# A change to a kernel

A Trainium2 kernel in raw Bass. Each change is traced through the code before it is run; then its result is given, and at the end why.

## The inputs

From the reference program:

~~~python
D_MODEL = 1024
BATCH = 1
SEQ = 512
DEPTH = 1
GDN_HEADS = 4
GDN_HEAD_DIM = 128
GDN_WIDTH = GDN_HEADS * GDN_HEAD_DIM
CONV_WIDTH = 4
CHUNK = 64
SWA_HEADS = 8
SWA_HEAD_DIM = 64
SWA_WIDTH = SWA_HEADS * SWA_HEAD_DIM
DILATED_CONFIGS = ((128, 1), (512, 4), (2048, 16))
BAND_BLOCK = 128
MIX_WIDTH = GDN_WIDTH + SWA_WIDTH
IN_SIZES = (3 * GDN_WIDTH, GDN_WIDTH, GDN_HEADS, GDN_HEADS, SWA_WIDTH, SWA_WIDTH, SWA_WIDTH)
IN_COLS = sum(IN_SIZES)
IN_SPLITS = tuple(int(c) for c in np.cumsum(IN_SIZES)[:-1])
D_FF = 2816
FFN_CONV_WIDTH = 3
RMS_EPS = 1e-6
L2_EPS = 1e-6
SSM_GROUP = 16
SSM_STATE = 64
SSM_WIDTH = D_MODEL // 2
SSM_GROUPS = SSM_WIDTH // SSM_GROUP
HEAD_DIM = 64
N_HEADS = D_MODEL // HEAD_DIM
N_KV = N_HEADS // 4
HPG = N_HEADS // N_KV
ATTN_WIDTH = N_HEADS * HEAD_DIM
KV_WIDTH = N_KV * HEAD_DIM
CMP_BLOCK = 32
CMP_STRIDE = 16
CMP_HIDDEN = 4 * HEAD_DIM
SLC_BLOCK = 64
SLC_TOPK = 16
WINDOW = 512
Q_CHUNK = 64
FORCED_SCORE = 1e4
N_GROUPS = 4
EPS = 1e-6
def setup_inputs(seed=0):
    out = dict(first_inputs(seed))
    for name, value in second_inputs(seed + 1).items():
        if name != "x":
            out[name + "_2"] = value
    return out
def setup_inputs(seed=0):
    import zlib
    import numpy as np
    out = dict(_drawn_inputs(seed))
    spreads = {}
    factors = {'ln1': 2.932,
     'gdn_norm': 5.278,
     'ln2': 3.687,
     'ada_b_2': 3.891,
     'norm1_g_2': 8.0,
     'ssm_lam_re_2': 8.0,
     'ssm_lam_im_2': 5.3,
     'ssm_log_dt_2': 5.835,
     'ssm_b_re_2': 7.019,
     'ssm_b_im_2': 7.405,
     'ssm_c_re_2': 8.0,
     'ssm_c_im_2': 7.351,
     'nsa_cmp_pos_2': 8.0,
     'norm2_g_2': 3.656,
     'moe_b_group_2': 8.0,
     'moe_b_expert_2': 8.0,
     'final_g_2': 2.786}
    for name, (base, spread) in spreads.items():
        noise = np.random.default_rng([zlib.crc32(name.encode()), seed]).standard_normal(out[name].shape)
        drawn = base * np.exp(spread * noise) if base else spread * noise
        out[name] = __import__('jax').numpy.asarray(drawn.astype(out[name].dtype))
    for name, factor in factors.items():
        out[name] = (out[name] * factor).astype(out[name].dtype)
    return out
~~~

## The kernel

This version passes the check below. Parts that the changes do not touch are left out, as marked.

~~~python
import math
from contextlib import ExitStack
from dataclasses import dataclass
import numpy as np
import concourse.bass as bass
from concourse import mybir
F32 = mybir.dt.float32
ALU = mybir.AluOpType
ACT = mybir.ActivationFunctionType
AX = mybir.AxisListType.X
NEG = -1e30
U32 = mybir.dt.uint32
F32R = mybir.dt.float32r
NSLOT = 4
NEXP = 32
NDYN = 16
NPAIR = NEXP // 2
# ... lines 18 to 24 left out
    at, n = {}, 0
    for name, *shape in items:
        w = int(np.prod(shape))
        at[name] = (n, shape)
# ... lines 29 to 76 left out
    def up(self, name, *key, by=1):
        self.n[name] = self.n.get(name, 0) + by
        self.value[(name, *key)] = self.n[name]
        return self.sem(name), by
    def at(self, name, *key):
        return self.sem(name), 1 if self.counted is None else self.counted[0][(name, *key)]
    def bank_now(self, *key):
        return self.ps[:, self.place[key], :]
    def bank(self, *key):
        return self.ps[:, 0 if self.counted is None else self.counted[1][key], :]
class Chain:
    def __init__(self, e, s, name):
        self.e, self.s, self.name = e, s, name
    def __call__(self, ins, *key):
        sem, by = self.s.up(self.name, *key)
        ins.then_inc(sem, by)
        self.e.wait_ge(sem, self.s.n[self.name])
# ... lines 94 to 97 left out
        self.held = set()
        self.next = {}
    def take(self, key, *until, hold=False, among=tuple(range(8))):
        turn = self.next.get(among, 0)
        while among[turn] in self.held:
            turn = (turn + 1) % len(among)
        b = among[turn]
        self.next[among] = (turn + 1) % len(among)
        for sig in self.out[b]:
            self.pe.wait_ge(*self.s.at(*sig))
        self.out[b] = until
        self.s.place[key] = b
        if hold:
            self.held.add(b)
        return self.ps[:, b, :]
    def drop(self, key):
        self.held.discard(self.s.place[key])
class Memory:
    def __init__(self, nc, ctx):
        self.nc, self.ctx, self.n = nc, ctx, 0
        self.A = ctx.enter_context(nc.sbuf_tensor("arena", [128, BASE], F32))
        self.PS = ctx.enter_context(nc.psum_tensor("banks", [128, 8, 512], F32))
        dram = lambda name, rows: nc.dram_tensor(name, (rows, 1024), F32, kind="Internal").ap()
        self.xs_d, self.xb_d, self.y_d = dram("xs_rows", 512), dram("x_rows", 512), dram("y_rows", 1024)
        self.ring = [self.at(SLOT * i, SLOT) for i in range(NSLOT)]
# ... lines 123 to 125 left out
        hx, units = self.upper(upper, "hx", [128, 2, 8, 512], F32R), self.upper(upper, "units", [128, 4, 2, 512], F32R)
        self.hx = {"in": hx}
        self.units = {"in": units}
# ... lines 129 to 158 left out
    def at(self, o, *shape):
        n = math.prod(shape)
        if o < BASE:
            assert o + n <= BASE, (o, n)
            ap = self.A[:, o:o + n]
        else:
            ap = self.plain[:, o - self.plain_at:o - self.plain_at + n]
        if len(shape) == 2:
            ap = ap.rearrange("p (a b) -> p a b", a=shape[0])
        elif len(shape) == 3:
            ap = ap.rearrange("p (a b c) -> p a b c", a=shape[0], b=shape[1])
        return ap
# ... lines 171 to 178 left out
    def common(self):
# ... lines 180 to 189 left out
        self.C = {n: part(self.col, COLS_AT, n) for n, *_ in COLS_ITEMS}
        self.ident, self.ones = self.K["ident"], self.K["ones"]
# ... lines 192 to 198 stand in the diff
        p = self.pbase
        self.yT = self.new(8, 512)
# ... lines 201 to 244 left out
    def ffn_views(self):
        self.top = p = self.pbase
        self.act = self.new(22, 512)
        self.x = self.new(4, 1024)
        self.xs1 = self.at(p + 4096, 4, 1024)
# ... lines 250 to 264 stand in the diff
        self.qT = self.attT = self.new(8, 512)
        self.nsa_more = [self.new(512) for _ in range(3)]
# ... lines 267 to 279 left out
        self.ng_tmp = self.at(p + 2048, 512)
# ... lines 281 to 311 left out
        self.t1, self.t2, self.sc = [self.at(p + 2048 + 512 * i, 512) for i in range(3)]
# ... lines 313 to 319 left out
        self.x4 = self.at(xo, 4, 1024)
# ... lines 321 to 327 left out
    def moe_views(self):
# ... lines 329 to 333 left out
        self.go, self.ge = new(4, 4), new(4, 4)
# ... lines 335 to 352 left out
        self.top = BASE
        self.gud = new(4096)
# ... lines 355 to 360 stand in the diff
        self.xTd = self.cst[:, c + 1024:c + 2048].rearrange("p (k n) -> p k n", k=8)
        self.sgbd = self.cst[:, c + 2048:c + 2304]
def flat2(ap):
    return [ap[:, 2 * i:2 * i + 2, :].rearrange("p a b -> p (a b)") for i in range(2)]
# ... lines 365 to 372 left out
H4 = [slice(128 * h, 128 * h + 128) for h in range(4)]
H64 = [slice(0, 64), slice(64, 128)]
def H128(i):
    return slice(128 * i, 128 * i + 128)
# ... lines 377 to 395 left out
class Plan:
    def __init__(self, m, I):
        self.chunks, self.ring, self.unit, self.step_of = {}, {}, {}, {}
# ... lines 399 to 403 left out
        for n in range(2):
            self.load(f"w_out{n}", I["w_out"][n], 1 + n)
        self.turn = 3
        for c in range(11):
# ... lines 408 to 418 stand in the diff
            self.load(f"cmp{kv}", I["cmp_w1"][kv])
        self.load("glu", I["glu"])
        self.load("ssm_wo", I["ssm_wo"])
# ... lines 422 to 434 left out
        for n in range(2):
            self.add(Chunk(f"w_out{n}", f"w_out{n}", w8(r(f"w_out{n}")), 8, "mid", True, m.yT))
        for c in range(11):
            self.add(Chunk(f"gu{c}", f"gu{c}", w8(r(f"gu{c}")), 8, "mid", False, lo="VG"))
        for n in range(2):
# ... lines 440 to 446 stand in the diff
        w = r("glu")[:, 0:2048].rearrange("p (k n) -> p k n", k=4)
        self.add(Chunk("glu", "glu", w, 4, "late", False, m.uT, (("merge_act", "gelu"),)))
        for c in range(2):
            self.add(Chunk(f"w2_{6 + c}", f"w2_{6 + c}", w8(r(f"w2_{6 + c}")), 8, "late", False))
# ... lines 451 to 459 left out
    def load(self, name, src, slot=None):
        if slot is None:
            slot = self.turn
            self.turn = (slot + 1) % NSLOT
        self.ring[name] = (slot, src)
    def units_of(self, part):
        return sum(p == part for p, _ in self.step_of)
    def add(self, c):
        c.acc = c.acc or c.name
        self.chunks[c.name] = c
# ... lines 470 to 474 left out
    def narrow(self, name, part):
        u = self.units_of(part)
        self.unit[name] = u
        self.step_of[part, u] = ("narrow", name)
# ... lines 479 to 512 left out
def act_program(nc, m, s, p, I):
    a, at, up = nc.scalar, s.at, s.up
    K, C = m.K, m.C
    func = a.activation
    def copy(dst, src, scale=1.0):
        return func(dst, src, ACT.Copy, scale=scale)
    def fence(i):
        a.drain().then_inc(*up("fence_act", i))
        a.wait_ge(*at("fence_pe", i))
        a.wait_ge(*at("fence_dve", i))
        a.wait_ge(*at("fence_pool", i))
    def rms(n, x, junk):
        for t in (0, 2):
            if n == "ln1":
                a.wait_ge(*at(f"x_in{t}"))
            if t:
                a.wait_ge(*at("norm_act", "sq", n, 0))
            func(junk, x[:, t, :], ACT.Square, accum_out=m.ss[:, t:t + 1]).then_inc(*up("norm_act", "sq", n, t))
        root(n, m.r4, m.rs_tmp[:, 0:4])
    def root(n, r, mean):
        a.wait_ge(*at("norm_dve", "mean", n))
        func(r, mean, ACT.Sqrt).then_inc(*up("norm_act", "root", n))
    def to_hx(n, part, scale, tmps):
        for f in range(8):
            hi = m.hx[part][:, 0, f, :]
            if tmps is None:
                a.wait_ge(*at("norm_pe", "xt", n, f))
                copy(hi, s.bank("hx", n, f), scale[:, f:f + 1]).then_inc(*up("norm_act", "hi", n, f))
            else:
                a.wait_ge(*at("norm_dve", "copied", n, f))
                copy(hi, tmps[f % 4]).then_inc(*up("norm_act", "hi", n, f))
    def hi_of(c, k, kind, src):
        u = p.unit[c.name, k, kind]
# ... lines 546 to 564 stand in the diff
            a.wait_ge(*at("gemm_pe", *p.step_of[part, u - 4]))
        copy(m.units[part][:, u % 4, 0, 0:8 * n], w.rearrange("p k n -> p (k n)")).then_inc(*up("gemm_act", "nhi", name))
    def item(name, i):
        c = p.chunks[name]
        b = s.bank(c.acc, i)
        if name in GU:
            f = 2 * int(name[2:]) + i % 2
            if i < 2:
                a.wait_ge(*at("gemm_pe", "step", name, c.kn - 1))
                if f >= 2:
                    a.wait_ge(*at("gemm_dve", "fconv", f - 2, 2))
                copy(m.fpad[f % 2][:, 2:514], b).then_inc(*up("gemm_act", "fpad", f))
# ... lines 577 to 602 left out
        elif name == "w2_2":
            dst = (m.kc2, m.vc2)[i // 2]
# ... lines 605 to 621 left out
    def attention(kind, np_, branches, P, T, st, dst):
        nu = 8 * np_
        for i in range(nu + 14):
            j = i - 3
            if 0 <= j < nu:
# ... lines 627 to 629 left out
                func(P[j % 6][:, 0:n], P[j % 6][:, 0:n], ACT.Exp, bias=st[:, 0, j:j + 1], scale=-1.0,
                     accum_out=st[:, 1, c:c + 1]).then_inc(*up(kind + "_act", "exp", j))
# ... lines 632 to 658 left out
    def ssm():
        for f in range(4):
            for step in range(28):
# ... lines 662 to 688 left out
                if step in (23, 25):
                    h = step // 2 - 11
                    a.wait_ge(*at("ssm_pe", "y", f, h))
                    copy(m.Yt[0:64, :, 4 * h:4 * h + 4, :].rearrange("p j g o -> p g j o"),
                         s.bank("ssm", "y", f, h)[0:64, :].rearrange("p (g j o) -> p g j o", g=4, j=8)
                         ).then_inc(*up("ssm_act", "y", f, h))
# ... lines 695 to 700 stand in the diff
    rms("ln1", m.x0, m.junk0[0])
    a.wait_ge(*at("dma_col"))
    to_hx("ln1", "in", C["ln1"], None)
    for c, name in enumerate(WIN):
# ... lines 705 to 714 left out
    ch = Chain(a, s, "gdn_act")
    def squares(t):
        for i in range(2):
            a.wait_ge(*at("gdn_dve", "qkv", t, i))
            for h in range(4):
                func(m.gjunk[8 * t + 4 * i + h], (m.qt, m.kt)[i][:, t, H4[h]], ACT.Square,
                     accum_out=g[:, 6 + i, 4 * t + h:4 * t + h + 1]).then_inc(*up("gdn_act", "sq", t, i, h))
# ... lines 722 to 728 left out
    ch(func(G3(11), G3(11), ACT.Exp, scale=-1.0))
# ... lines 730 to 740 left out
        for n, dst in enumerate((m.KT, m.BT, m.QT, m.DT)):
# ... lines 742 to 764 left out
    for c in range(8):
        t, rows = c // 2, H64[c % 2]
        a.wait_ge(*at("gdn_pe", "o", c))
        copy(m.O[rows, t, :], s.bank("gdn", "o", c)[rows, :]).then_inc(*up("gdn_act", "O", c))
        if c % 2:
            a.wait_ge(*at("gdn_act", "O", c))
            for h in range(4):
                func(m.Y[:, t, H4[h]], m.O[:, t, H4[h]], ACT.Square,
                     accum_out=g[:, 1, 4 * t + h:4 * t + h + 1]).then_inc(*up("gdn_act", "osq", t, h))
    root("go", g[:, 1, :], m.rs_tmp[:, 0:16])
    for f in (0, 2):
        a.wait_ge(*at("gdn_pe", "yT", f))
        copy(m.yT[:, f, :], s.bank("gdn", "yT", f), C["gdn"][:, 0:1]).then_inc(*up("gdn_act", "yT", f))
# ... lines 778 to 806 stand in the diff
         ACT.Sigmoid).then_inc(*up("gemm_act", "rows", "wng"))
    for i in range(4):
        item("w2_5", i)
    fence(13)
    a.dma_start(m.sb.rearrange("p a g i -> p (a g i)"), I["ssm_bc"]).then_inc(*up("dma_ssm", by=16))
# ... lines 812 to 886 left out
    for i in range(NPAIR):
# ... lines 888 to 892 left out
        if i % 2:
            a.wait_ge(*at("moe_pe", "gud", i))
            if d:
                a.wait_ge(*at("moe_pe", "aTd", d - 1))
# ... lines 897 to 903 left out
        rows_out("dn", i, out_of(i))
        if i % 2 == 0 and i:
# ... lines 906 to 921 stand in the diff
    tt, ts, stt = v.tensor_tensor, v.tensor_scalar, v.scalar_tensor_tensor
    SUB, ADD, MUL = ALU.subtract, ALU.add, ALU.mult
    RND, INV2PI = 12582912.0, 0.15915494309189535
    def fence(i):
        v.drain().then_inc(*up("fence_dve", i))
        v.wait_ge(*at("fence_pe", i))
        v.wait_ge(*at("fence_act", i))
        v.wait_ge(*at("fence_pool", i))
    def rms(n, x, junk):
        for t in (1, 3):
            if n == "ln1":
                v.wait_ge(*at(f"x_in{t}"))
            if t == 3:
                v.wait_ge(*at("norm_dve", "sq", n, 1))
            v.tensor_tensor_reduce(junk, x[:, t, :], x[:, t, :], 1.0, 0.0, MUL, ADD,
                                   m.ss[:, t:t + 1]).then_inc(*up("norm_dve", "sq", n, t))
        v.wait_ge(*at("norm_act", "sq", n, 2))
        rstd(n, m.r4, m.ss, 1024.0)
# ... lines 940 to 949 stand in the diff
        ch(tt(q, q, mean, MUL))
        ch(ts(q, q, -0.5, 1.5, MUL, ADD))
        ch(tt(r, r, q, MUL), "rstd", n)
    def scale_rows(n, dst, x):
        for t in (0, 2):
            ts(dst[:, t, :], x[:, t, :], m.r4[:, t:t + 1], None, MUL).then_inc(*up("norm_dve", "scaled", n, t))
    def to_hx(n, part, scale, bias, tmps):
        def lo(f):
            v.wait_ge(*at("norm_act", "hi", n, f))
            tt(m.hx[part][:, 1, f, :], tmps[f % 4], m.hx[part][:, 0, f, :].bitcast(F32),
               SUB).then_inc(*up("norm_dve", "lo", n, f))
        for f in range(8):
            b = s.bank("hx", n, f)
            if tmps is None:
                v.wait_ge(*at("norm_act", "hi", n, f))
                stt(m.hx[part][:, 1, f, :], b, scale[:, f:f + 1], m.hx[part][:, 0, f, :].bitcast(F32), MUL,
                    SUB).then_inc(*up("norm_dve", "lo", n, f))
            else:
                v.wait_ge(*at("norm_pe", "xt", n, f))
                if f >= 4 and f % 2:
                    v.wait_ge(*at("norm_pool", "lo", n, f - 4))
# ... lines 971 to 976 stand in the diff
        U = m.units[c.part]
        tt(U[:, u % 4, 1, :], src, U[:, u % 4, 0, :].bitcast(F32), SUB).then_inc(*up("gemm_dve", "lo", c.part, u))
    def gemm(name, before=None, between=None):
        c = p.chunks[name]
        for k in range(c.kn):
            if c.lo[k % 2] == "V":
# ... lines 983 to 989 stand in the diff
                between(k)
    def narrow(name, n, w, part, tmp):
        u = p.unit[name] % 4
        U = m.units[part]
        v.wait_ge(*at("gemm_act", "nhi", name))
        tt(U[:, u, 1, 0:8 * n], w.rearrange("p k n -> p (k n)"), U[:, u, 0, 0:8 * n].bitcast(F32),
           SUB).then_inc(*up("gemm_dve", "nlo", name))
        v.wait_ge(*at("gemm_pe", "narrow", name))
        v.tensor_copy(tmp[0:n, :], s.bank("narrow", name)[0:n, :]).then_inc(*up("gemm_dve", "narrow", name))
    def item(name, i):
# ... lines 1000 to 1032 left out
        elif name in ("w_in5", "w2_3"):
            dst, key = (m.kbT, "kb") if name == "w_in5" else (m.kTs, "kt2")
            v.wait_ge(*at(*done))
            v.tensor_copy(dst[:, i, :], b).then_inc(*up("gemm_dve", key, i))
        elif name.startswith(("w_out", "down")):
            n = int(c.acc[-1])
            x = m.x4 if name.startswith("w_out2") else m.x
            dst = x[:, i, n * 512:(n + 1) * 512]
# ... lines 1041 to 1049 left out
                v.tensor_copy(m.qT[:, f, :], b).then_inc(*up("gemm_dve", "q2", f))
        elif name == "w2_2":
            dst = (m.kc2, m.vc2)[i // 2]
# ... lines 1053 to 1059 left out
                v.tensor_copy(m.uT[:, i, :], b).then_inc(*up("gemm_dve", "u2", i))
# ... lines 1061 to 1098 left out
        ch = Chain(v, s, "swa_dve")
# ... lines 1100 to 1108 left out
        ch = Chain(v, s, "nsa_dve")
# ... lines 1110 to 1118 left out
        ch = Chain(v, s, "ssm_dve")
# ... lines 1120 to 1137 left out
        ch = Chain(v, s, "ssm_dve")
# ... lines 1139 to 1147 left out
        ch = Chain(v, s, "ssm_dve")
# ... lines 1149 to 1182 left out
        ch = Chain(v, s, "ssm_dve")
# ... lines 1184 to 1250 left out
        ins = v.memset(m.cpad[i][:, 0:3], 0.0)
# ... lines 1252 to 1254 left out
    for c, name in enumerate(WIN):
        def between(k):
            if c >= 3 and k in (0, 6):
                swa_table(2 * c - 6 + k // 6)
# ... lines 1259 to 1266 left out
    ch = Chain(v, s, "gdn_dve")
# ... lines 1268 to 1270 left out
        for i, dst in enumerate((m.qt, m.kt)):
# ... lines 1272 to 1283 left out
        ins = ts(m.gm[:, :, c, :], G3(1), K["blk"][:, 64 * c:64 * c + 1], None, MUL)
# ... lines 1285 to 1307 left out
        for n, (src, fi) in enumerate(((m.kt, 7), (m.kt, 8), (m.qt, 6))):
# ... lines 1309 to 1355 left out
    for f in (1, 3):
        v.wait_ge(*at("gdn_pe", "yT", f))
        ts(m.yT[:, f, :], s.bank("gdn", "yT", f), C["gdn"][:, 0:1], None, MUL).then_inc(*up("gdn_dve", "yT", f))
    fence(9)
# ... lines 1360 to 1372 stand in the diff
    v.wait_ge(*at("norm_dve", "fpads"))
    v.wait_ge(*at("ada_act"))
    def ada(c, ks):
        slot = p.ring[f"ada{c}"][0]
        ac, w = m.ada_acc[c % 2], w8(m.ring[slot])
        for k in ks:
            if k == 0:
                v.wait_ge(*at(f"ring{slot}", f"ada{c}"))
# ... lines 1381 to 1386 left out
            ins.then_inc(*up("gemm_dve", *(("ada", c) if k == 7 else ("ada_step", c, k))))
    def ada_add(c):
        v.wait_ge(*at("ada_pe", c))
        tt(m.mod[:, 4 * c:4 * c + 4], s.bank("ada", c)[:, 0:4], C["adab"][:, 4 * c:4 * c + 4],
           ADD).then_inc(*up("gemm_dve", "mod", c))
    for c, name in enumerate(GU):
        def between(k):
            if c and k >= 4:
# ... lines 1395 to 1430 stand in the diff
    fence(13)
    v.memset(m.kcT, 0.0).then_inc(*up("cmp_dve", "kc0"))
# ... lines 1433 to 1457 left out
    ch = Chain(v, s, "cmp_dve")
# ... lines 1459 to 1538 left out
    for i in range(NPAIR):
# ... lines 1540 to 1546 left out
        if i >= 2:
            v.wait_ge(*at("moe_pe", "dn", i - 2, 1))
# ... lines 1549 to 1555 left out
            rows_out("dnd", d - 1, more_of(d - 1))
    rows_out("dnd", NPAIR // 2 - 1, NBLK - 1)
# ... lines 1558 to 1573 stand in the diff
    SUB, ADD, MUL = ALU.subtract, ALU.add, ALU.mult
    RND = 12582912.0
    ch = Chain(v, s, "route")
    R = lambda i: m.rt[:, i, :]
    lg, go, ge, el, oh = m.lg, m.go, m.ge, m.el, m.oh
# ... lines 1579 to 1596 left out
    ch(stt(el, oh[0], NEG, el, MUL, ADD))
    first_max(el, 8, R(3), oh[1], m.mk)
    ch(tt(R(4), R(3), R(2), SUB), "esub")
    v.wait_ge(*at("route_act", "eexp"))
# ... lines 1601 to 1607 stand in the diff
        for t in range(4):
            ch(tt(mk2[k][:, t, :].rearrange("p (g e) -> p g e", g=4), bc(go[:, t, :].unsqueeze(2), 4, 8),
# ... lines 1610 to 1631 left out
        for src, dst in ((blk, bk), (pos, ik)):
# ... lines 1633 to 1668 left out
def pool_program(nc, m, s, p, I):
    g, at, up = nc.gpsimd, s.at, s.up
    K = m.K
    tt, ts = g.tensor_tensor, g.tensor_scalar
    SUB, ADD, MUL = ALU.subtract, ALU.add, ALU.mult
    def fence(i):
        g.drain().then_inc(*up("fence_pool", i))
        g.wait_ge(*at("fence_pe", i))
        g.wait_ge(*at("fence_act", i))
        g.wait_ge(*at("fence_dve", i))
    fill = Chain(g, s, "fill_pool")
    def scale_rows(n, dst, x):
        g.wait_ge(*at("norm_dve", "rstd", n))
        for t in (1, 3):
            ts(dst[:, t, :], x[:, t, :], m.r4[:, t:t + 1], None, MUL).then_inc(*up("norm_pool", "scaled", n, t))
    def to_hx(n, tmps):
        for f in range(1, 8, 2):
            g.wait_ge(*at("norm_act", "hi", n, f))
            tt(m.hx["mid"][:, 1, f, :], tmps[f % 4], m.hx["mid"][:, 0, f, :].bitcast(F32),
               SUB).then_inc(*up("norm_pool", "lo", n, f))
    def gemm(name):
        c = p.chunks[name]
        U = m.units[c.part]
        for k in range(1, c.kn, 2):
            u = p.unit[name, k, "w"]
            g.wait_ge(*at("gemm_act", "hi", c.part, u))
            tt(U[:, u % 4, 1, :], c.w[:, k, :], U[:, u % 4, 0, :].bitcast(F32),
               SUB).then_inc(*up("gemm_pool", "lo", c.part, u))
    def attention():
        for n in range(16):
            pr = n // 2
            dst = m.att[:, :, H128(pr)].rearrange("p t (a d) -> p t a d", a=2)
# ... lines 1701 to 1728 left out
                tt(hv(m.Kd[:, t, :]), hv(m.kt[:, t, :]), fac(10, t), MUL).then_inc(*up("gdn_pool", "Kd", t))
    for t in range(4):
# ... lines 1731 to 1744 stand in the diff
    fill(g.memset(m.T, 0.0), "T")
    fill(g.memset(m.Hb[:, :, 0:1], 0.0), "Hb")
    attention()
    fence(16)
    for c in range(2):
        for i in range(4):
            g.wait_ge(*at("gemm_dve", "ms", c, i))
            dst = m.mT[:, 4 * c + i, :]
            tt(dst, dst, m.tm1[i], ADD).then_inc(*up("gemm_pool", "mT", c, i))
# ... lines 1754 to 1758 left out
        ins = g.memset(ap, 0.0)
# ... lines 1760 to 1811 left out
ITEMS = {8: {2: (0,), 3: (1,), 4: (2,), 5: (3,)}, 6: {1: (0,), 2: (1,), 3: (2,), 4: (3,)}, 4: {1: (0,), 2: (1,), 3: (2, 3)}}
WIN = [f"w_in{c}" for c in range(7)]
GU = [f"gu{c}" for c in range(11)]
DOWN = [f"down{n}{i}" for n in range(2) for i in range(3)]
W2 = [f"w2_{c}" for c in range(6)]
MERGE = ["glu", "w2_6", "w2_8", "nsa_wo0", "ssm_wo0", "w2_7", "w2_9", "nsa_wo1", "ssm_wo1"]
def pe_program(nc, m, s, p):
    pe, at, up = nc.tensor, s.at, s.up
    K, C, ident, ones = m.K, m.C, m.ident, m.ones
    banks = Banks(pe, s, m.PS)
    take, drop = banks.take, banks.drop
    def tp(o, i, rows=128):
        return pe.transpose(o, i, ident[0:rows, 0:rows])
# ... lines 1825 to 1829 left out
    def fence(i):
        pe.drain().then_inc(*up("fence_pe", i))
        pe.wait_ge(*at("fence_act", i))
        pe.wait_ge(*at("fence_dve", i))
        pe.wait_ge(*at("fence_pool", i))
    def to_hx(n, src, biased):
        for f in range(8):
            b = take(("hx", n, f), ("norm_dve", "copied" if biased else "lo", n, f))
            if f == 0:
                pe.wait_ge(*at("norm_dve", "scaled", n, 2))
                pe.wait_ge(*at("norm_pool", "scaled", n, 3))
# ... lines 1841 to 1852 stand in the diff
            for i in range(4):
# ... lines 1854 to 1859 stand in the diff
            if c.act is None:
                wait_hx(hx[0], k, hx[1])
                ah, al = m.hx[hx[2]][:, 0, k, :], m.hx[hx[2]][:, 1, k, :]
            else:
                au = p.unit[name, k, "a"]
                pe.wait_ge(*at("gemm_dve", "lo", c.part, au))
# ... lines 1866 to 1876 left out
    def narrow(name, n, tmp, hx):
        U, u = m.units[p_part[name]], p.unit[name] % 4
        H = m.hx[hx[2]]
        hi, lo = U[:, u, 0, 0:8 * n], U[:, u, 1, 0:8 * n]
# ... lines 1881 to 1932 left out
        def bank(key, *until):
            return take(("ssm", *key), until, among=(7,))
# ... lines 1935 to 2092 left out
    for c in range(8):
        t, o = c // 2, 64 * (c % 2)
        rows = slice(o, o + 64)
        sc = [slice(128 * h + o, 128 * h + o + 64) for h in range(4)]
# ... lines 2097 to 2115 left out
    for f in range(4):
        b = take(("gdn", "yT", f), (("gdn_act", "gdn_dve")[f % 2], "yT", f))
        for t in range(4):
            if f == 0:
                pe.wait_ge(*at("gdn_dve", "on", t))
            ins = tp(b[:, H4[t]], m.O[:, t, H4[f]])
        ins.then_inc(*up("gdn_pe", "yT", f))
# ... lines 2123 to 2151 stand in the diff
        w = m.ring[slot].rearrange("p (k n) -> p k n", k=16)
        src = (m.kc2, m.vc2)[kv]
        pe.wait_ge(*at(f"ring{slot}", f"cmp{kv}"))
# ... lines 2155 to 2205 left out
        cmp_pv(t - 1)
    cmp_pv(3)
    fence(15)
# ... lines 2209 to 2215 stand in the diff
    fence(17)
    to_hx("n2", m.xs5, True)
# ... lines 2218 to 2224 left out
    group(b[:, 128:160], [(ones, m.mks[:, t, :]) for t in range(4)]).then_inc(*up("route_pe", "pos"))
# ... lines 2226 to 2247 left out
    def down(key, aT, w, i, n_out):
# ... lines 2249 to 2306 left out
def sp_program(nc, m, s, p, I, out):
    sp, at, up = nc.sync, s.at, s.up
    before = {}
    def fence(i):
        sp.wait_ge(*at("fence_pe", i))
        sp.wait_ge(*at("fence_act", i))
        sp.wait_ge(*at("fence_dve", i))
        sp.wait_ge(*at("fence_pool", i))
# ... lines 2315 to 2326 left out
    def load(name):
        slot, src = p.ring[name]
        if slot in before:
            read(before[slot])
        before[slot] = name
        sp.dma_start(m.ring[slot][:, 0:src.shape[-1]], src).then_inc(*up(f"ring{slot}", name, by=16))
# ... lines 2333 to 2376 left out
    def chunks(m, kt=None):
# ... lines 2378 to 2399 left out
    gu = np.concatenate([wg.reshape(1024, 11, 256), wu.reshape(1024, 11, 256)], 2).reshape(1024, 5632)
    wd = f("w_down")[0].reshape(22, 128, 2, 512)
    down = np.zeros((6, 128, 4096), np.float32)
    for n in range(2):
        for i, kn in enumerate((8, 8, 6)):
# ... lines 2405 to 2417 left out
        "ln1": tiles(f("ln1")[0]), "ln2": tiles(f("ln2")[0]), "n1": tiles(f("norm1_g_2")[0]),
        "n2": tiles(f("norm2_g_2")[0]), "cqkv": tiles(f("conv_qkv")[0]), "gdn": f("gdn_norm")[0][:, None],
# ... lines 2420 to 2455 left out
        I = {n[3:]: nc.dram_tensor(n, a.shape, F32, kind="ExternalInput").ap() for n, a in arrays.items()}
# ... lines 2457 to 2462 left out
~~~

## The check

Each version is built for the chip and then run in the instruction-level simulator with its race detector on. The run must end, and the outputs must be finite and agree with the reference within bounds. A version can fail by a data race, a semaphore race, a deadlock, NaN or inf, wrong values, a read of memory that it has not written, or a refusal by the build. The simulator fills memory that was never written with NaN and refuses most reads of bytes that still belong to an earlier tile. The race detector takes semaphore waits and drains, with what follows from them, as order. Queue order serves between TensorE's matmuls and transposes, except in the row-tile case below; on another engine it does not order a compute instruction's write after an earlier compute instruction's read, whatever the distance. It also counts as data races, when nothing orders them, two engines on one PSUM bank and 32-partition quadrant, reads included; two matmuls from different row tiles of one tiling mode into one bank and quadrant; and two Pool instructions in which different Q7 cores both read or both write the same 16 partitions, the cores being counted from each operand's start partition. A wait on an engine's compute instruction covers its earlier compute instructions. Most reads of SBUF or PSUM bytes last written under another tensor's name are refused, padding included.

## Change 1, to the kernel above

~~~diff
--- before.py
+++ after.py
@@ -192,7 +192,8 @@
         self.K["iota32"], self.K["iota16"] = self.K["iota"][:, 0:32], self.K["iota"][:, 0:16]
         self.rs_tmp = self.new(64)
         small = self.new(8)
-        self.ss, self.r4 = small[:, 0:4], small[:, 4:8]
+        self.ss, self.r4, self.r8 = small[:, 0:4], small[:, 4:8], small
+        self.sums = self.rs_tmp[:, 8:24].rearrange("p (h n) -> p h n", h=2)
         self.mod, self.cs, self.sc1, self.sc2 = self.new(48), self.new(8), self.new(8), self.new(8)
         self.pbase = self.top
     def project_views(self):
@@ -250,15 +251,16 @@
         self.fpad = [self.new(514) for _ in range(2)]
         self.facc = [self.new(512) for _ in range(2)]
         self.ada_acc = [self.new(512) for _ in range(2)]
-        self.lnf = self.act[:, 0:2, :].rearrange("p a b -> p (a b)")
-        self.junk2 = flat2(self.act[:, 8:16, :])
+        o = p + 15360
+        self.sqj, self.sqj2 = [self.at(o + 512 * i, 512) for i in range(2)], self.at(o + 2052, 512)
+        self.lnf = self.at(o + 1028, 1024)
+        self.xl = self.at(p, 4, 1024)
     def mix_views(self):
         p = self.pbase
         self.xo = xo = p + 4096
         self.o_grow = o_grow = xo + 4096
         self.o_att = o_att = o_grow + 1024
         self.grow = self.at(o_grow, 1024)
-        self.xs2 = self.at(p, 4, 1024)
         self.hx_tmp1 = [self.at(xo + 512 * i, 512) for i in range(4)]
         self.top = o_att
         self.att = self.new(4, 1024)
@@ -355,6 +357,7 @@
         self.dnd = [new(2048) for _ in range(2)]
         self.gx = [new(1024) for _ in range(2)]
         self.xT = [new(8, 128) for _ in range(2)]
+        self.fg = self.xT[0].rearrange("p k n -> p (k n)")
         c = CONST_AT["triU"][0]
         assert c + 2304 <= CONST_AT["valid"][0]
         self.gxd = self.cst[:, c:c + 1024]
@@ -408,11 +411,11 @@
             self.load(f"gu{c}", I["w_gu"][c])
             if c:
                 self.load(f"ada{c - 1}", I["ada"][c - 1])
-        for c in (10, 11):
-            self.load(f"ada{c}", I["ada"][c])
         for n in range(2):
             for i, kn in enumerate((8, 8, 6)):
                 self.load(f"down{n}{i}", I["w_down"][3 * n + i][:, 0:kn * 512])
+                if n == 0 and i:
+                    self.load(f"ada{9 + i}", I["ada"][9 + i])
         for c in range(6):
             self.load(f"w2_{c}", I["w_in2"][c])
         for kv in range(2):
@@ -440,7 +443,7 @@
             for i, kn in enumerate((8, 8, 6)):
                 w = r(f"down{n}{i}")[:, 0:kn * 512].rearrange("p (k n) -> p k n", k=kn)
                 self.add(Chunk(f"down{n}{i}", f"down{n}{i}", w, kn, "mid", True, m.act[:, 8 * i:8 * i + kn, :],
-                               (("gemm_dve", "act", 21),), i == 0, i == 2, f"down{n}"))
+                               (("gemm_dve", "act", 8 * i + kn - 1),), i == 0, i == 2, f"down{n}"))
         for c in range(6):
             self.add(Chunk(f"w2_{c}", f"w2_{c}", w8(r(f"w2_{c}")), 8, "mid", c == 4))
         self.narrow("wng", "mid")
@@ -546,19 +549,44 @@
         if u >= 4:
             a.wait_ge(*at("gemm_pe", *p.step_of[c.part, u - 4]))
         copy(m.units[c.part][:, u % 4, 0, :], src).then_inc(*up("gemm_act", "hi", c.part, u))
-    def gemm(name, before=None):
+    squared = []
+    def square(n, j, h, t, x):
+        if len(squared) > 1:
+            a.wait_ge(*at(*squared[-2]))
+        key = ("norm_act", "sq", n, j, h, t)
+        func(m.sqj[len(squared) % 2], x[:, t, 512 * h:512 * h + 512], ACT.Square,
+             accum_out=m.sums[:, h, 4 * j + t:4 * j + t + 1]).then_inc(*up(*key))
+        squared.append(key)
+    def begin(name):
         c = p.chunks[name]
-        slot = p.ring[c.load][0]
-        a.wait_ge(*at(f"ring{slot}", c.load))
+        a.wait_ge(*at(f"ring{p.ring[c.load][0]}", c.load))
         for sig in c.ready:
             a.wait_ge(*at(*sig))
+    def units(name, *ks):
+        c = p.chunks[name]
+        for k in ks:
+            hi_of(c, k, "w", c.w[:, k, :])
+    def first_gemm(name, n, dst, x, r, hx_hi):
+        units(name, 2)
+        a.wait_ge(*at("norm_dve", "rstd", n))
+        for t in (2, 3):
+            copy(dst[:, t, 0:512], x[:, t, 0:512], r[:, t:t + 1]).then_inc(*up("norm_act", "scaled", n, 0, t))
+        for f in range(8):
+            hx_hi(f)
+            if f + 3 < 8:
+                units(name, f + 3)
+    def gemm(name, before=None, between=None):
+        c = p.chunks[name]
+        begin(name)
         for k in range(c.kn):
             hi_of(c, k, "w", c.w[:, k, :])
             if c.act is not None:
                 hi_of(c, k, "a", c.act[:, k, :])
-            for i in ITEMS[c.kn].get(k, ()):
+            for i in ITEMS[6 if name == "down00" else c.kn].get(k, ()):
                 if before:
                     item(before, i)
+            if between:
+                between(k)
     def narrow(name, n, w, part):
         u = p.unit[name]
         if u >= 4:
@@ -695,6 +723,7 @@
     def row_of(key):
         a.wait_ge(*at("row_pe", key, 7))
         copy(m.grow[:, 0:512], s.bank("row", key, 0)).then_inc(*up("row_act", key, 0))
+    ones1 = m.ones[:, 0:1]
     x_v = I["x"].rearrange("(t p) d -> p t d", p=128)
     a.dma_start(m.cst, I["consts"]).then_inc(*up("dma_cst", by=16))
     a.dma_start(m.col, I["cols"]).then_inc(*up("dma_col", by=16))
@@ -778,29 +807,62 @@
     fence(9)
     a.dma_start(m.x, x_v).then_inc(*up("dma_x", by=16))
     gemm("w_out0")
-    gemm("w_out1", "w_out0")
-    a.wait_ge(*at("gemm_dve", "add", "w_out1", 3))
-    rms("ln2", m.x, m.xs1[:, 0, :])
-    to_hx("ln2", "mid", C["ln2"], None)
-    fence(10)
+    def between(k):
+        if 3 <= k < 7:
+            a.wait_ge(*at("gemm_dve", "add", "w_out0", k - 3))
+            square("ln2", 0, 0, k - 3, m.x)
+    gemm("w_out1", "w_out0", between)
+    begin("gu0")
+    units("gu0", 0, 1)
+    for t in range(4):
+        a.wait_ge(*at("gemm_dve", "add", "w_out1", t))
+        square("ln2", 0, 1, t, m.x)
+    root("ln2", m.r4, m.rs_tmp[:, 0:4])
+    def hx_hi(f):
+        a.wait_ge(*at("norm_pe", "xt", "ln2", f))
+        copy(m.hx["mid"][:, 0, f, :], s.bank("hx", "ln2", f), C["ln2"][:, f:f + 1]).then_inc(*up("norm_act", "hi", "ln2", f))
+    first_gemm("gu0", "ln2", m.xs1, m.x, m.r4, hx_hi)
     func(m.cs, C["c"], ACT.Silu).then_inc(*up("ada_act"))
     for c, name in enumerate(GU):
-        gemm(name, GU[c - 1] if c else None)
-    for i in range(4):
-        item("gu10", i)
-    for name in DOWN:
-        gemm(name)
-    a.wait_ge(*at("gemm_dve", "add", "down1", 3))
-    a.dma_start(m.lnf, I["lnf"]).then_inc(*up("dma_lnf", by=16))
-    rms("lnf", m.x, m.junk2[0])
-    fence(11)
-    a.dma_start(m.xb_d.rearrange("(t p) d -> p t d", p=128), m.x).then_inc(*up("dma_xb", by=16))
-    rms("n1", m.x, m.xs2[:, 0, :])
-    to_hx("n1", "mid", None, m.hx_tmp1)
-    fence(12)
-    a.wait_ge(*at("dma_xb"))
+        if c:
+            gemm(name, GU[c - 1])
+    for c, name in enumerate(DOWN):
+        def between(k):
+            if c == 4:
+                t, j = divmod(k, 2)
+                a.wait_ge(*(at("norm_dve", "xl", 0, t) if j else at("gemm_dve", "add", "down0", t)))
+                square("n1", j, 0, t, m.xl if j else m.x)
+        gemm(name, None if c else "gu10", between)
+        if c == 0:
+            a.wait_ge(*at("gemm_dve", "act", 21))
+            a.dma_start(m.lnf, I["lnf"]).then_inc(*up("dma_lnf", by=16))
+    func(m.rs_tmp[:, 63:64], ones1, ACT.Sqrt)
+    begin("w2_0")
+    units("w2_0", 0, 1)
+    for t in range(4):
+        if t < 3:
+            a.wait_ge(*at("gemm_dve", "add", "down1", t))
+            square("n1", 0, 1, t, m.x)
+        a.wait_ge(*at("norm_dve", "xl", 1, t))
+        square("n1", 1, 1, t, m.xl)
+    root("n1", m.r8, m.rs_tmp[:, 0:8])
+    def hx_hi(f):
+        a.wait_ge(*at("norm_dve", "copied", "n1", f))
+        copy(m.hx["mid"][:, 0, f, :], m.hx_tmp1[f % 4]).then_inc(*up("norm_act", "hi", "n1", f))
+    first_gemm("w2_0", "n1", m.x, m.xl, m.r8, hx_hi)
     for c, name in enumerate(W2):
-        gemm(name, W2[c - 1] if c else None)
+        def between(k):
+            if c == 1 and k in (0, 1, 6, 7):
+                t = k % 4 if k < 2 else k - 4
+                xt = m.xl[:, t, :]
+                copy(xt, xt, m.r4[:, t:t + 1]).then_inc(*up("norm_act", "xb", t))
+        if c:
+            gemm(name, W2[c - 1], between)
+        if c == 1:
+            a.wait_ge(*at("norm_act", "xb", 3))
+            a.dma_start(m.xb_d.rearrange("(t p) d -> p t d", p=128), m.xl).then_inc(*up("dma_xb", by=16))
+        if c == 4:
+            a.wait_ge(*at("dma_xb"))
     narrow("wng", 48, C["wng"], "mid")
     a.wait_ge(*at("gemm_pe", "rows", "wng"))
     func(m.gates.rearrange("p a b -> p (a b)"), s.bank("rows", "wng")[:, 0:192],
@@ -906,16 +968,20 @@
             rows_out("dnd", d - 1, more_of(d - 1))
     more_hidden(NPAIR // 2 - 1)
     rows_out("dnd", NPAIR // 2 - 1, NBLK - 1)
+    a.wait_ge(*at("moe_pe", "gu", NPAIR - 2))
+    a.dma_start(m.fg, I["fg"]).then_inc(*up("dma_fg", by=16))
     yr = m.y_d.rearrange("(t p k) d -> t p (k d)", p=128, k=2)
     for n in range(NBLK - 4, NBLK):
         a.wait_ge(*at(f"yo{n % 4}", n))
     a.wait_ge(*at("moe_pe", "gu", NPAIR - 1))
     for t in range(4):
         a.dma_start(m.ring[t][:, 0:2048], yr[t]).then_inc(*up(f"y_in{t}", by=16))
-    a.wait_ge(*at("fin_dve", "grow", 3))
-    a.dma_start(m.grow, I["fg"]).then_inc(*up("dma_fg", by=16))
-    a.wait_ge(*at("fin_dve", "x", 3))
-    rms("fg", m.x4, m.att[:, 0, :])
+    for t in range(4):
+        a.wait_ge(*at("fin_dve", "x", t))
+        if t:
+            a.wait_ge(*at("norm_act", "sq", "fg", t - 1))
+        func(m.att[:, 0, :], m.x4[:, t, :], ACT.Square, accum_out=m.ss[:, t:t + 1]).then_inc(*up("norm_act", "sq", "fg", t))
+    root("fg", m.r4, m.rs_tmp[:, 0:4])
 def dve_program(nc, m, s, p):
     v, at, up = nc.vector, s.at, s.up
     K, C, ident, ones = m.K, m.C, m.ident, m.ones
@@ -940,10 +1006,12 @@
     def rstd(n, r, ss, width):
         k = r.shape[-1]
         mean, q = m.rs_tmp[:, 0:k], m.rs_tmp[:, 32:32 + k]
-        ch = Chain(v, s, "norm_dve")
-        if n not in ("gqk", "go"):
+        if n in ("ln1", "n2"):
             v.wait_ge(*at("norm_dve", "sq", n, 3))
         ts(mean, ss, 1.0 / width, 1e-6, MUL, ADD).then_inc(*up("norm_dve", "mean", n))
+        newton(n, r, mean, q)
+    def newton(n, r, mean, q):
+        ch = Chain(v, s, "norm_dve")
         v.wait_ge(*at("norm_act", "root", n))
         ch(v.reciprocal(r, r))
         ch(tt(q, r, r, MUL))
@@ -971,6 +1039,15 @@
                 ts(tmps[f % 4], b, scale[:, f:f + 1], bias[:, f:f + 1], MUL, ADD).then_inc(*up("norm_dve", "copied", n, f))
                 if f % 2 == 0:
                     lo(f)
+    def scale_halves(n, dst, x, r):
+        for h, t in ((0, 0), (0, 1), (1, 0), (1, 1), (1, 2), (1, 3)):
+            q = slice(512 * h, 512 * h + 512)
+            ts(dst[:, t, q], x[:, t, q], r[:, t:t + 1], None, MUL).then_inc(*up("norm_dve", "scaled", n, h, t))
+    def units(name, *ks):
+        c = p.chunks[name]
+        for k in ks:
+            if k < 8 and c.lo[k % 2] == "V":
+                lo_of(c, k, "w", c.w[:, k, :])
     def lo_of(c, k, kind, src):
         u = p.unit[c.name, k, kind]
         v.wait_ge(*at("gemm_act", "hi", c.part, u))
@@ -983,7 +1060,7 @@
                 lo_of(c, k, "w", c.w[:, k, :])
             if c.act is not None:
                 lo_of(c, k, "a", c.act[:, k, :])
-            for i in ITEMS[c.kn].get(k, ()):
+            for i in ITEMS[6 if name == "down00" else c.kn].get(k, ()):
                 if before:
                     item(before, i)
             if between:
@@ -1360,13 +1437,20 @@
     gemm("w_out0")
     v.wait_ge(*at("dma_x"))
     gemm("w_out1", "w_out0")
+    units("gu0", 0, 1)
     for i in range(4):
         item("w_out1", i)
-    v.wait_ge(*at("gemm_dve", "add", "w_out1", 3))
-    rms("ln2", m.x, m.xs1[:, 1, :])
-    scale_rows("ln2", m.xs1, m.x)
-    to_hx("ln2", "mid", C["ln2"], None, None)
-    fence(10)
+    ch = Chain(v, s, "norm_dve")
+    v.wait_ge(*at("norm_act", "sq", "ln2", 0, 1, 3))
+    ch(tt(m.ss, m.sums[:, 0, 0:4], m.sums[:, 1, 0:4], ADD))
+    rstd("ln2", m.r4, m.ss, 1024.0)
+    scale_halves("ln2", m.xs1, m.x, m.r4)
+    for f in range(8):
+        v.wait_ge(*at("norm_act", "hi", "ln2", f))
+        H = m.hx["mid"]
+        stt(H[:, 1, f, :], s.bank("hx", "ln2", f), C["ln2"][:, f:f + 1], H[:, 0, f, :].bitcast(F32), MUL,
+            SUB).then_inc(*up("norm_dve", "lo", "ln2", f))
+        units("gu0", f + 2)
     for i in range(2):
         ins = v.memset(m.fpad[i][:, 0:2], 0.0)
     ins.then_inc(*up("norm_dve", "fpads"))
@@ -1395,36 +1479,64 @@
                 ada(c - 1, (2 * k - 8, 2 * k - 7))
             if k == 1 and c > 2:
                 ada_add(c - 3)
-        gemm(name, GU[c - 1] if c else None, between)
-    for i in range(4):
-        item("gu10", i)
-    ada_add(8)
-    ada(10, range(8))
-    ada(11, range(8))
-    for c in (9, 10, 11):
-        ada_add(c)
+        if c:
+            gemm(name, GU[c - 1], between)
+    def times_lnf(h, t):
+        q = slice(512 * h, 512 * h + 512)
+        v.wait_ge(*at("dma_lnf"))
+        v.wait_ge(*at("gemm_dve", "add", f"down{h}", t))
+        tt(m.xl[:, t, q], m.x[:, t, q], m.lnf[:, q], MUL).then_inc(*up("norm_dve", "xl", h, t))
     for c, name in enumerate(DOWN):
-        gemm(name, "down02" if c == 3 else None)
+        def between(k):
+            if c in (1, 3):
+                ada(10 + c // 2, (k,))
+            if k == 1 and c in (0, 1, 4, 5):
+                ada_add((8, 9, 0, 0, 10, 11)[c])
+            if c == 4 and k % 2 == 0:
+                times_lnf(0, k // 2)
+            if c == 5 and k == 4:
+                v.wait_ge(*at("gemm_dve", "mod", 11))
+                stt(m.sc1, m.mod[:, 8:16], 1.0, C["n1"], ADD, MUL)
+                stt(m.sc2, m.mod[:, 32:40], 1.0, C["n2"], ADD, MUL).then_inc(*up("norm_dve", "sc"))
+        gemm(name, {0: "gu10", 3: "down02"}.get(c), between)
+    units("w2_0", 0, 1)
     for i in range(4):
         item("down12", i)
-    v.wait_ge(*at("gemm_dve", "add", "down1", 3))
-    rms("lnf", m.x, m.junk2[1])
-    v.wait_ge(*at("dma_lnf"))
-    for t in range(4):
-        stt(m.x[:, t, :], m.x[:, t, :], m.r4[:, t:t + 1], m.lnf, MUL, MUL).then_inc(*up("norm_dve", "xb", t))
-    fence(11)
-    stt(m.sc1, m.mod[:, 8:16], 1.0, C["n1"], ADD, MUL)
-    stt(m.sc2, m.mod[:, 32:40], 1.0, C["n2"], ADD, MUL).then_inc(*up("norm_dve", "sc"))
-    v.wait_ge(*at("norm_dve", "sc"))
-    rms("n1", m.x, m.xs2[:, 1, :])
-    scale_rows("n1", m.xs2, m.x)
-    to_hx("n1", "mid", m.sc1, m.mod[:, 0:8], m.hx_tmp1)
-    fence(12)
-    v.wait_ge(*at("dma_xb"))
+        times_lnf(1, i)
+    v.tensor_tensor_reduce(m.sqj2, m.x[:, 3, 512:1024], m.x[:, 3, 512:1024], 1.0, 0.0, MUL, ADD,
+                           m.sums[:, 1, 3:4]).then_inc(*up("norm_dve", "sq", "n1"))
+    v.wait_ge(*at("norm_dve", "sq", "n1"))
+    v.wait_ge(*at("norm_act", "sq", "n1", 1, 1, 3))
+    ch = Chain(v, s, "norm_dve")
+    mean, q = m.rs_tmp[:, 0:8], m.rs_tmp[:, 32:40]
+    ch(tt(q, m.sums[:, 0], m.sums[:, 1], ADD))
+    ch(ts(q, q, 1.0 / 1024, None, MUL))
+    ch(ts(mean[:, 4:8], q[:, 0:4], 1e-6, None, ADD))
+    stt(mean[:, 0:4], mean[:, 4:8], 1e-6, q[:, 4:8], MUL, ADD).then_inc(*up("norm_dve", "mean", "n1"))
+    v.wait_ge(*at("norm_dve", "mean", "n1"))
+    newton("n1", m.r8, mean, q)
+    scale_halves("n1", m.x, m.xl, m.r8)
+    def copied(f):
+        if f < 8:
+            v.wait_ge(*at("norm_pe", "xt", "n1", f))
+            ts(m.hx_tmp1[f % 4], s.bank("hx", "n1", f), m.sc1[:, f:f + 1], m.mod[:, f:f + 1], MUL,
+               ADD).then_inc(*up("norm_dve", "copied", "n1", f))
+    copied(0)
+    copied(1)
+    for f in range(8):
+        v.wait_ge(*at("norm_act", "hi", "n1", f))
+        tt(m.hx["mid"][:, 1, f, :], m.hx_tmp1[f % 4], m.hx["mid"][:, 0, f, :].bitcast(F32),
+           SUB).then_inc(*up("norm_dve", "lo", "n1", f))
+        units("w2_0", f + 2)
+        copied(f + 2)
+    v.wait_ge(*at("gemm_pe", "step", "w2_0", 7))
     v.memset(m.kc2[64:128, :, 511:512], 0.0)
     v.memset(m.vc2[64:128, :, 511:512], 0.0).then_inc(*up("cmp_dve", "ends"))
     for c, name in enumerate(W2):
-        gemm(name, W2[c - 1] if c else None)
+        if c == 5:
+            v.wait_ge(*at("dma_xb"))
+        if c:
+            gemm(name, W2[c - 1])
     narrow("wng", 48, C["wng"], "mid", m.ng_tmp)
     for i in range(4):
         item("w2_5", i)
@@ -1558,16 +1670,16 @@
     ch = Chain(v, s, "fin_dve")
     R = lambda i: m.rt[:, i, :]
     for t in range(4):
-        yt = m.ring[t]
+        y1, y2 = m.ring[t][:, 0:1024], m.ring[t][:, 1024:2048]
         v.wait_ge(*at(f"y_in{t}"))
-        ch(ts(yt[:, 0:1024], yt[:, 0:1024], R(5)[:, t:t + 1], None, MUL))
-        ch(stt(yt[:, 0:1024], yt[:, 1024:2048], R(6)[:, t:t + 1], yt[:, 0:1024], MUL, ADD))
-        ch(tt(yt[:, 0:1024], yt[:, 0:1024], m.grow, MUL), "grow", t)
-        ch(tt(m.x4[:, t, :], m.x4[:, t, :], yt[:, 0:1024], ADD), "x", t)
-    rms("fg", m.x4, m.att[:, 1, :])
+        ch(stt(y1, y2, R(4)[:, t:t + 1], y1, MUL, ADD))
+        ch(stt(y1, y1, R(5)[:, t:t + 1], m.grow, MUL, MUL))
+        ch(tt(m.x4[:, t, :], m.x4[:, t, :], y1, ADD), "x", t)
+    v.wait_ge(*at("norm_act", "sq", "fg", 3))
+    rstd("fg", m.r4, m.ss, 1024.0)
     v.wait_ge(*at("dma_fg"))
     for t in range(4):
-        stt(m.x4[:, t, :], m.x4[:, t, :], m.r4[:, t:t + 1], m.grow, MUL, MUL).then_inc(*up("fin_dve", "out", t))
+        stt(m.x4[:, t, :], m.x4[:, t, :], m.r4[:, t:t + 1], m.fg, MUL, MUL).then_inc(*up("fin_dve", "out", t))
 def dve_route(v, m, s):
     at, up, K = s.at, s.up, m.K
     tt, ts, stt = v.tensor_tensor, v.tensor_scalar, v.scalar_tensor_tensor
@@ -1601,7 +1713,6 @@
     ch(ts(R(5), R(4), 1.0, None, ADD))
     ch(v.reciprocal(R(5), R(5)))
     ch(tt(R(5), R(5), R(1), MUL))
-    ch(tt(R(6), R(5), R(4), MUL))
     mk2, mks, pos, q_, blk = m.mk2, m.mks, m.pos, m.q_, m.blk
     cnt, nov, cum, ob, bk, ik = m.cnt, m.nov, m.cum, m.ob, m.bk, m.ik
     for k in range(2):
@@ -1731,14 +1842,8 @@
         g.wait_ge(*at("gdn_act", "osq", t, 3))
         tt(m.O[:, t, :], m.O[:, t, :], m.z[:, t, :], MUL).then_inc(*up("gdn_pool", "oz", t))
     fence(9)
-    scale_rows("ln2", m.xs1, m.x)
-    fence(10)
     for name in GU:
         gemm(name)
-    fence(11)
-    scale_rows("n1", m.xs2, m.x)
-    to_hx("n1", m.hx_tmp1)
-    fence(12)
     fence(13)
     fence(14)
     fence(15)
@@ -1841,12 +1946,29 @@
             for t in range(4):
                 ins = tp(b[:, t * 128:(t + 1) * 128], src[:, t, f * 128:(f + 1) * 128])
             ins.then_inc(*up("norm_pe", "xt", n, f))
+    def hx_tile(n, src, f, copied, among=tuple(range(8))):
+        if f == 0:
+            pe.wait_ge(*at("norm_dve", "scaled", n, 0, 1))
+            pe.wait_ge(*at("norm_act", "scaled", n, 0, 3))
+        if f == 4:
+            pe.wait_ge(*at("norm_dve", "scaled", n, 1, 3))
+        b = take(("hx", n, f), ("norm_dve", "copied" if copied else "lo", n, f), among=among)
+        for t in range(4):
+            ins = tp(b[:, H4[t]], src[:, t, H128(f)])
+        ins.then_inc(*up("norm_pe", "xt", n, f))
+    def first_gemm(name, n, src, copied):
+        hx_tile(n, src, 0, copied)
+        hx_tile(n, src, 1, copied)
+        def ahead(k):
+            if k + 2 < 8:
+                hx_tile(n, src, k + 2, copied, tuple(b for b in range(8) if b not in banks.held))
+        gemm(name, (n, False, "mid"), ahead)
     def wait_hx(n, k, biased):
         if biased and k % 2:
             pe.wait_ge(*at("norm_pool", "lo", n, k))
         else:
             pe.wait_ge(*at("norm_dve", "lo", n, k))
-    def gemm(name, hx=None):
+    def gemm(name, hx=None, ahead=None):
         c = p.chunks[name]
         U = m.units[c.part]
         if c.first:
@@ -1854,6 +1976,8 @@
                 take((c.acc, i), *p.eviction(c, i), hold=True)
         bs = [s.bank_now(c.acc, i) for i in range(4)]
         for k in range(c.kn):
+            if ahead:
+                ahead(k)
             wu = p.unit[name, k, "w"]
             wh, wl = U[:, wu % 4, 0, :], U[:, wu % 4, 1, :]
             pe.wait_ge(*at("gemm_pool" if c.lo[k % 2] == "G" else "gemm_dve", "lo", c.part, wu))
@@ -2123,29 +2247,28 @@
     fence(9)
     gemm("w_out0")
     gemm("w_out1")
-    to_hx("ln2", m.xs1, False)
-    fence(10)
-    def ada_sum(c):
-        b = take(("ada", c), ("gemm_dve", "mod", c))
+    def ada_sum(c, among=tuple(range(8))):
+        b = take(("ada", c), ("gemm_dve", "mod", c), among=among)
         pe.wait_ge(*at("gemm_dve", "ada", c))
         ac = m.ada_acc[c % 2]
         for i in range(4):
             ins = pe.matmul(b[:, i:i + 1], ac[:, H4[i]], ones[:, 0:1], start=True, stop=True)
         ins.then_inc(*up("ada_pe", c))
     for c, name in enumerate(GU):
-        gemm(name, ("ln2", False, "mid"))
+        if c:
+            gemm(name, ("ln2", False, "mid"))
+        else:
+            first_gemm(name, "ln2", m.xs1, False)
         if c > 1:
             ada_sum(c - 2)
-    for c in (9, 10, 11):
-        ada_sum(c)
-    for name in DOWN:
+    for c, name in enumerate(DOWN):
         gemm(name)
-    fence(11)
-    to_hx("n1", m.xs2, True)
-    fence(12)
-    for name in W2:
-        gemm(name, ("n1", True, "mid"))
-    narrow("wng", 48, m.ng_tmp, ("n1", True, "mid"))
+        if c in (0, 3, 4):
+            ada_sum((9, 0, 0, 10, 11)[c], tuple(b for b in range(8) if b not in banks.held))
+    first_gemm(W2[0], "n1", m.x, True)
+    for name in W2[1:]:
+        gemm(name, ("n1", False, "mid"))
+    narrow("wng", 48, m.ng_tmp, ("n1", False, "mid"))
     fence(13)
     for kv in range(2):
         slot = p.ring[f"cmp{kv}"][0]
@@ -2209,7 +2332,7 @@
     run(attention("nsa", nsa_pairs, 2, m.nsa_P, m.nsa_T, m.att, (0, 1, 2), (3, 4), (5, 6)), ssm())
     fence(16)
     for name in MERGE:
-        gemm(name, ("n1", True, "mid"))
+        gemm(name, ("n1", False, "mid"))
     row_of("g1", m.row_tmp1)
     gemm("w_out20")
     gemm("w_out21")
~~~

### Trace

1. Hunks in order.
- Memory: `r8`, `sums` (rs_tmp 8:24), `sqj`, `sqj2`, `lnf`, `xl` as aliases. `xs2` and `junk2` go, and `fg` aliases `xT[0]`.
- Plan: ada10 and ada11 load after down01 and down02. The down chunks wait for their own act tiles.
- ACT: `square`, `begin`, `units`, `first_gemm`. Fences 10 to 12 go, and xb is scaled in place and stored from `xl`. `fg` loads early.
- DVE: `newton`, `scale_halves`, `units`, `times_lnf`, ada work inside DOWN, fused n1 statistics, shorter final combine, R(6) gone.
- Pool: ln2 and n1 work removed.
- PE: `hx_tile`, `first_gemm`, `ahead`, ada sums between down chunks, n1 unbiased waits.

2. Addresses, relative to p. act is 0..11264 and x is 11264..15360. fpad is 15360..16388, facc ..17412, ada_acc ..18436. So `sqj` lies in fpad, `lnf` is exactly facc, and `sqj2` (o+2052) is ada_acc[0]. `xl` is act tiles 0..7, `xs1` tiles 8..15, `hx_tmp1` tiles 8..11. All are one arena, so no foreign tensor name arises.

3. ln2 sums. ACT squares half 0 of row t at w_out1 k=3..6 after `add w_out0 t`. DVE makes that add at k=2+t, needing only earlier hi units, so nothing blocks. Half 1 follows `add w_out1 t`. Junk reuse waits on `squared[-2]`, which has the same parity. DVE waits on key (0,1,3), the last square, then adds the halves. `rstd` skips its old sq wait, but the Chain on `m.ss` covers it. The fpads memset and ACT's first fpad copies come after the squares through waits.

4. Could first_gemm gu0 deadlock? Put w_out0 in banks a..a+3 and w_out1 in a+4..a+7. Tiles 0 and 1 take a and a+1; gu0 holds a+2..a+5, waiting on w_out1 items 0 and 1. DVE issues these after units 0,1, whose ACT hi needs only w_out1 steps 4 and 5. Tile 2 waits at most for lo 0 or a finished add. ACT goes hi 0, unit 3, hi 1, unit 4. Unit 4 waits for step 0, which needs tile 2, lo 0 and unit 0, none of which needs unit 4. Middle: unit 6 needs step 2, hence tile 4, whose `scaled,1,3` DVE issued before its loop. Last: unit 7 comes after hi 4 and needs step 3 and tile 5. `f + 3 < 8` ends it. Pool supplies odd lo units. No cycle.

5. Are tile rows complete? Columns 0:512 come from DVE for t=0,1 and from ACT for t=2,3. The f==0 waits name (0,1) and (0,3), and f==4 waits for (1,3). ACT and DVE reads of an hx bank are ordered by `hi`, and reuse waits for DVE's `lo`.

6. gu10 into down00. Per GU step the banks advance by five: gu10 b..b+3, ada8 b+4, then down00 b+5,b+6,b+7,b. The last needs gu10 item 0. Down units come two per k, so k=0 and k=1 fill four slots and depend only on gu10 steps. `ITEMS[6]` runs item 0 at k=1, before unit 4 is needed. Had it been k=2, ACT would have stuck. DVE also does item 0 before `ada_add(8)`. Closed.

7. ada sums. PE does 9 after down00, 10 after down10, 11 after down11. DVE builds 10 in c=1 and 11 in c=3, and adds 8, 9, 10, 11 at c=0, 1, 4, 5 with k=1. Before ada(10) overwrites acc[0], ada_add(8) has waited for PE; likewise 9 before 11. Held banks are excluded from `among`. down10 starts at b+1, so it does not wait for down02's banks. The loads rotate down00 s, down01 s+1, ada10 s+2, down02 s+3, ada11 s, down10 s+1. Each reuse waits for a reader that comes earlier on every queue.

8. Act tiles against `xl` and `lnf`. times_lnf(0,t) overwrites tile 2t at down11 k=2t. down10 was the last reader. At down11 k=0 DVE's wait on ACT's hi implies down10 step 6, for which PE waited on DVE's own lo up to tile 6. So the DVE write after its own read is ordered by semaphores, not by queue position. Odd tiles are written after down12. The lnf DMA into facc follows ACT's wait for `act 21`, which covers the fpad and facc users too. Square k odd waits for xl made at DVE's k-1.

9. n1 arithmetic. With A the mean of x squared and B that of x·lnf, the combined factor is rsqrt(B + eps(A+eps)). The code puts A+eps in mean[4:8] and that expression in mean[0:4]. r8[4:8] is exactly `m.r4`, used for xb. sums[1,3] for j=0 comes from DVE, and ACT skips t=3 there. `sqj2` overwrites ada_acc[0] after ada_add(10). Each dependent step is chained or waited for, as the Trainium skill's VectorE page asks for a same-engine read after write.

10. n1 tiles. `scale_halves` overwrites m.x after the last square, whose key (1,1,3) DVE awaited. `copied(4)` overwrites tmp 0: its wait on xt 4 follows PE's wait on lo 0, and hi 0 was awaited. copied(f+2) needs tile f+2, which PE issues before step f. ACT's unit f+3 needs step f-1. No cycle. sc1 comes after `mod 11`, and PE's scaled wait covers it before the first use. hx mid is rewritten only after PE's last gu matmul. MERGE and the narrow wait on DVE's lo for every k, matching who writes it now.

11. xb. ACT scales `xl` in place at k=0,1,6,7 of w2_1, after all scaled reads. The DMA waits for xb 3. Later writers of p..p+4096: `ng_tmp` at p+2048 comes after DVE's dma_xb wait at c==5, and ACT waits after c==4. Do w2_0..w2_3 outputs or kc2 lie in that range? Those view lines are left out. The printed att begins at p+9216 and qT above it.

12. Tail. `fg` overwrites xT[0] after `gu 14`, its last use if pairs alternate. `(y1 + R4*y2)*R5*grow` equals the old R5 and R6 form. Whether left-out route lines rewrite R(4) cannot be seen. The "x" keys precede each square, and DVE awaits sq 3. All operands are fp32 SBUF with [P,1] scalars, legal on VectorE. Fences 10 to 12 vanish in all four printed engines; the SP body is mostly left out.

13. Weighing. No printed line yields a cycle, an unordered access or a changed value. The riskiest new access is DVE's `times_lnf` over act tiles, closed by the down11 hi wait through down10 step 6. The residue is unseen placement against the late xb DMA, and R(4). The forecast is a pass.

Verdict before the run: it passes the check (chance of passing: 80 in 100).

### Result

The version passed the check. It also gave the right result on a Trainium2 chip.

## Why change 1 passed

A near version read memory that it had not written, or went out of bounds:

~~~text
RuntimeError: Attempt to read data for sbuf tensor arena (id: 6) accessed memory that's uninitialized
~~~

From that version to this one:

~~~diff
--- before.py
+++ after.py
@@ -1495,5 +1495,5 @@
             if c == 4 and k % 2 == 0:
                 times_lnf(0, k // 2)
-            if c == 5 and k == 6:
+            if c == 5 and k == 4:
                 v.wait_ge(*at("gemm_dve", "mod", 11))
                 stt(m.sc1, m.mod[:, 8:16], 1.0, C["n1"], ADD, MUL)
~~~

`DOWN` lists `down00` to `down12`, so `c == 5` is `down12`, built with `kn` 6. `gemm` calls `between(k)` only for k = 0 to 5. The fused n1 path now writes `m.sc1` and `m.sc2` in exactly one place, the hook guarded by `if c == 5 and k == 4:`. That trip exists. It comes after `ada_add(11)` at k = 1, and the hook waits for `("gemm_dve", "mod", 11)` before the two `stt` lines.

The first reader is `copied(0)`, which takes `m.sc1[:, f:f + 1]` after waiting for `norm_pe xt`. PE signals that only after `scaled` keys that DVE raises later than the hook, so the write is ordered before the read.

In the near version the guard was `k == 6`, a trip that a six-step chunk never has. Neither `stt` was emitted and nothing else printed fills those columns. The run stopped with an uninitialized read in `arena`, where `m.sc1` lives. The message names no instruction; the read in `copied(0)` is the likely one.

The old code wrote both tiles unconditionally after `fence(11)`. The deciding rules are the loop bound in the code and the check's refusal of a read of unwritten memory.

The trace in hindsight. The forecast was right, but no step tested whether the only write of `sc1` is reached. Step 10 says "sc1 comes after `mod 11`", which is true, without counting that `down12` runs k = 0 to 5.

Step 4 is false in "needs only w_out1 steps 4 and 5". `w_out1` has an activation operand and makes two units per k, so gu0 units 0 and 1, four units later than their slots' last users, both wait for step 6. The absence of a cycle survives.

Steps 11 and 12 left open unseen views against the late xb DMA, and R(4); the pass settles both for the check. The correct chip output also found nothing wrong there.

To carry over. When an unconditional write is moved into a per-step hook guarded by chunk and step numbers, check that the guarded step exists in that chunk's own length, here 6 rather than 8, and that it comes before the first reader.
